# A change to a kernel

A Trainium2 kernel in raw Bass. Each change is traced through the code before it is run; then its result is given, and at the end why.

## The inputs

From the reference program:

~~~python
D_MODEL = 1024
BATCH = 1
SEQ = 256
DEPTH = 2
GRID_W = 64
CTX_LEN = 256
N_HEADS = 8
N_KV_HEADS = 2
HEAD_DIM = 128
Q_PER_KV = N_HEADS // N_KV_HEADS
ROPE_THETA = 10000.0
Q_BLOCK = 128
GLA_HEADS = 4
GLA_DK = D_MODEL // 2 // GLA_HEADS
GLA_DV = D_MODEL // GLA_HEADS
GLA_RANK = 16
GLA_TAU = 16.0
GLA_CHUNK = 64
CONV_CH = D_MODEL
CONV_WIDTH = 31
D_FF = -(-8 * D_MODEL // (3 * 256)) * 256
ALPHA = (2.0 * DEPTH) ** 0.25
BETA = (8.0 * DEPTH) ** -0.25
NORM_EPS = 1e-6
ATT_Q = N_HEADS * HEAD_DIM
ATT_KV = N_KV_HEADS * HEAD_DIM
GLA_K = GLA_HEADS * GLA_DK
GLA_V = GLA_HEADS * GLA_DV
N_BRANCH = 3
MEM_SPLITS = (ATT_KV, ATT_KV, GLA_K, GLA_V, 2 * GLA_RANK)
REST_SPLITS = (ATT_Q, GLA_K, GLA_V, 2 * CONV_CH, N_BRANCH * D_MODEL)
MEM_COLS = sum(MEM_SPLITS)
IN_COLS = MEM_COLS + sum(REST_SPLITS)
D_MIX = D_MODEL
N_MIXERS = 4
D_GROUP = D_MIX // N_MIXERS
MLA_HEADS = 4
MLA_Q_RANK = D_MODEL // 4
MLA_KV_RANK = D_MODEL // 8
MLA_NOPE = 64
MLA_ROPE = 32
CONV_WIDTH_2 = 3
def setup_inputs(seed=0):
    out = dict(first_inputs(seed))
    for name, value in second_inputs(seed + 1).items():
        if name != "x":
            out[name + "_2"] = value
    return out
def setup_inputs(seed=0):
    import zlib
    import numpy as np
    out = dict(_drawn_inputs(seed))
    spreads = {}
    factors = {'ctx': 4.276,
     'c_ctx': 3.286,
     'b_ada': 3.908,
     'q_norm': 38.585,
     'k_norm': 40.969,
     'gla_w_a2': 8.0,
     'gla_b_a': 5.518,
     'gla_norm': 58.639,
     'conv_b_dw': 8.0,
     'conv_ln_g': 35.425,
     'conv_ln_b': 30.262,
     'mla_q_norm_2': 3.652}
    for name, (base, spread) in spreads.items():
        noise = np.random.default_rng([zlib.crc32(name.encode()), seed]).standard_normal(out[name].shape)
        drawn = base * np.exp(spread * noise) if base else spread * noise
        out[name] = jnp.asarray(drawn.astype(out[name].dtype))
    for name, factor in factors.items():
        out[name] = (out[name] * factor).astype(out[name].dtype)
    return out
~~~

## The kernel

This version passes the check below. Parts that the changes do not touch are left out, as marked.

~~~python
import concourse.bass as bass
import numpy as np
from concourse import mybir
from concourse.alu_op_type import AluOpType as ALU
from contextlib import ExitStack
P = 128
D = 1024
KC = D // P
S = 256
QT = S // P
CTX, LAT = 0, 1
DEPTH = 2
EPS = 1e-6
ALPHA = (2.0 * DEPTH) ** 0.25
HEADS, KVH, DH = 8, 2, 128
GH, GDK, GDV, RANK, TAU = 4, 128, 256, 16, 16.0
# ... lines 17 to 20 left out
HALF = FC // 2
# ... lines 22 to 30 left out
TILES = 8
SLOTS = 3
PIECES = 4
ADA_CHUNKS = 6 * D // P
ADA_FIRST = 2 * D // P
# ... lines 36 to 59 left out
GLR = 32 + RANK
# ... lines 61 to 64 left out
        self.of = {}
    def up(self, name, k=1):
        self.of[name] = self.of.get(name, 0) + k
        return self.of[name]
    def at(self, name):
        return self.of.get(name, 0)
def spread(units, steps):
    return [[u for k, u in enumerate(units) if k * steps // len(units) == j] for j in range(steps)]
def ada_units(l, s, stage):
    counts = {(0, CTX): (14, 3, 8, 4, 3), (0, LAT): (12, 0, 12, 0, 3), (1, LAT): (14, 0, 4, 0, 3)}[l, s]
    first = ADA_FIRST if s == CTX else 27 if l else 0
    at = first + sum(counts[:stage])
    return [("ada", (max(l, s), c)) for c in range(at, at + counts[stage])]
GLA_STAGE, HEAD_STAGE, ATT_STAGE, OUT_STAGE, NORM_STAGE = range(5)
def woven(a, b):
# ... lines 80 to 85 stand in the diff
    return dict(zip((0, 2, 4), ada_units(l, s, HEAD_STAGE)))
def attention_fill(l, s):
    return woven([("go", c) for c in range(5, KC)] + [("gc", c) for c in range(KC)], ada_units(l, s, ATT_STAGE))
def gla_fill(l, s):
# ... lines 90 to 95 left out
PASSES = [(l, s) for l in range(DEPTH) for s in (CTX, LAT)]
# ... lines 97 to 100 left out
STATE_UNITS = [(kind, 2 * d + k) for d in range(2) for kind in ("kt", "st") for k in range(2)]
MEMORY_UNITS = [("kg", 2), ("kg", 3)] + [("vg", c) for c in range(GH)]
def gla_steps(l, s):
    steps = spread(gla_fill(l, s), STEPS)
    if s == CTX:
        for k, u in enumerate(STATE_UNITS):
            steps[HAT_STEP + 5 + k // 2].append(u)
    return steps
ADA_LATER = [u for l, s in PASSES if whole(l, s)
# ... lines 110 to 116 stand in the diff
    ACT = mybir.ActivationFunctionType
    AXX = mybir.AxisListType.X
    with ExitStack() as ctx:
        def sb(name, shape, dt=F32):
            return ctx.enter_context(nc.sbuf_tensor(name, shape, dt))
        def sem(name):
            return ctx.enter_context(nc.semaphore(name))
# ... lines 124 to 129 left out
        with nc.sbuf_tensor("s_f32", [P, 2 * HALF, S], F32) as s_f32:
# ... lines 131 to 134 left out
        with (nc.sbuf_tensor("below_a_hi", [P, 16 * S], F32), nc.sbuf_tensor("a_hi", [P, HEADS, S], F32R) as a_hi,
              nc.sbuf_tensor("below_a_lo", [P, 8 * S], F32), nc.sbuf_tensor("a_lo", [P, HEADS, S], F32R) as a_lo):
            pass
        arena = sb("arena", [P, 74 * S])
        arena1 = arena[:, 0:40 * S]
        arena2 = arena[:, 40 * S:72 * S]
        gate_buf = sb("gate_buf", [P, 2, S])
        y_buf = sb("y_buf", [P, 2, S])
# ... lines 143 to 145 left out
        vec1 = sb("vec1", [P, DEPTH, N_VEC1])
        vec2 = sb("vec2", [P, DEPTH * N_VEC2 + KC])
        cvec = sb("cvec", [P, KC, 2])
        a_raw = sb("a_raw", [P, KC, P])
        mod = sb("mod", [P, DEPTH, 48, 2])
# ... lines 151 to 156 left out
        def view(t, at, *shape):
            n = int(np.prod(shape))
            v = t[:, at:at + n]
            if len(shape) == 2:
                return v.rearrange("p (a b) -> p a b", a=shape[0])
            if len(shape) == 3:
                return v.rearrange("p (a b c) -> p a b c", a=shape[0], b=shape[1])
            if len(shape) == 4:
                return v.rearrange("p (a b c d) -> p a b c d", a=shape[0], b=shape[1], c=shape[2])
            return v
        K = view(arena, 0, KVH, 2 * S)
# ... lines 168 to 172 left out
        Z = view(arena, 32 * S, 2 * GH, S)
        DL = view(arena, 32 * S, 2, GH, S)
        B = view(arena, 40 * S, 2 * GH, S)
        A = view(arena, 48 * S, GH, QT, S)
        rbuf = s_f32[:, 0:KC, :]
        O = s_f32[:, HALF:HALF + KC, :]
        HAT = O.rearrange("p (h d) t -> p h d t", d=2)
        KT = [s_f32[:, at:at + 2, :].rearrange("p a (b k) -> p (a b) k", k=P) for at in (KC, HALF + KC)]
        Q = view(arena, 16 * S, HEADS, S)
        hsq = [view(arena, 48 * S, KVH, S)[:, c, :] for c in range(KVH)] + [view(arena, 32 * S, HEADS, S)[:, c, :] for c in range(HEADS)]
        hsq_memory = hsq[KVH:2 * KVH]
        gsq = view(arena, 40 * S, KC, S)
        gbuf = view(arena, 40 * S, KC, S)
        probs = view(arena, 48 * S, 2, 2 * S)
        probsT = view(arena, 52 * S, 2, 2 * QT, P)
        YP = view(arena, 56 * S, KC, S + 2 * PAD)
        glr = view(arena, 65 * S, S)
        CV = view(arena, 66 * S, KC, S)
        csq = view(arena, 48 * S, KC, S)
        W = view(arena, 40 * S, KC, S)
# ... lines 193 to 200 stand in the diff
        for name, shape in (("cq", (2, S)), ("ckv", (1, S)), ("kr", (1, S)), ("qh", (MH, S)), ("kh", (MH, S)),
                            ("vm", (QT, MH * MV)), ("gb", (2, S)), ("gc", (2, S)), ("uc", (2, S)), ("zp", (2, S + 2)),
                            ("up", (2, S + 16)), ("qs", (2, S)), ("ks", (1, S))):
            w2[name] = view(arena1, a, *shape)
            a += int(np.prod(shape))
        small2 = view(arena1, 40 * S - DEPTH * N_SMALL2, DEPTH, N_SMALL2)
        assert a <= 40 * S - DEPTH * N_SMALL2
        a = 0
        for name, shape in (("probs", (2, 2 * S)), ("probsT", (2, 2 * QT, P)), ("scores", (2, 2 * S)), ("p2", (2, S + 16)),
                            ("p4", (2, S + 16))):
            w2[name] = view(arena2, a, *shape)
            a += int(np.prod(shape))
        assert a + N_CONST2 <= 8192
        const2 = arena2[:, 8192 - N_CONST2:8192]
        w2["p8"] = view(arena2, 0, 2, S + 16)
        w2["p16"] = view(arena2, 1024, 2, S + 16)
        w2["pooled"] = view(arena2, 2048, 2, S)
# ... lines 218 to 223 stand in the diff
        def c2(name):
            at, n = CONST2[name]
            return const2[:, at:at + n]
        def v1(l, name, c=0):
            at = VEC1[name][0] + c
            return vec1[:, l, at:at + 1]
        def v2(l, name, c=0):
            at = l * N_VEC2 + VEC2[name][0] + c
            return vec2[:, at:at + 1]
# ... lines 233 to 245 stand in the diff
                 "sum_ready",
                 "x_ready", "r_ready",
                 "mean_done", "xc_ready", "sq_ready", "var_done", "std_ready",
# ... lines 249 to 254 left out
                 "og_ready", "dve_step", "act_step", "pooled_ready", "yb_ready", "fin_ready")
        sems = {name: sem(name) for name in NAMES}
        block = ctx.enter_context(nc.Block())
        class Place:
# ... lines 259 to 269 left out
            def up(self, name, k=1):
                return self.value(name, self.n.up(name, k))
# ... lines 272 to 281 left out
            def leave(self):
# ... lines 283 to 287 left out
                self.split += self.split - self.first[1]
                self.tile += self.tile - self.first[0]
                self.tile_done = self.tile
        PARAMS = 16 * 6
        @block.sync
        def _(sp):
# ... lines 294 to 301 stand in the diff
            sp.dma_start(wglr[:, :], glr_in).then_inc(sems["params"], 16)
            sp.dma_start(wa2[:, :, :], a2_in).then_inc(sems["params"], 16)
            sp.dma_start(stage[:, :, :], mask_in).then_inc(sems["params"], 16)
            sp.dma_start(vec2[:, :], vec2_in).then_inc(sems["params"], 16)
            sp.dma_start(X[:, :, S:2 * S], xt_in[:, :, S:2 * S]).then_inc(sems["params"], 16)
            with sp.Fori(1, LOADS // SLOTS) as i:
                for s in range(SLOTS):
                    sp.wait_ge(sems["lo_ready"], i * SLOTS + (s + 1 - SLOTS))
                    sp.dma_start(w_raw[:, s, :], stream[bass.ds(i * SLOTS + s, 1)].rearrange("a p n -> p (a n)")
                                 ).then_inc(landed[s], 16)
            sp.wait_ge(sems["fin_ready"], 1)
            sp.dma_start(out, W[:, :, :]).then_inc(sems["stored"], 16)
            sp.wait_ge(sems["stored"], 16)
        ffn_at = []
        @block.tensor
        def _(pe):
# ... lines 318 to 330 left out
            def bank():
                c = n.up("lin_done")
                if c > 4:
                    pe.wait_ge(sems["lin_evac"], at.value("lin_evac", c - 4))
                return at.next_bank()
            def done(mm):
                mm.then_inc(sems["lin_done"], 1)
            def dense(hi, lo, ready=None, kcs=KC):
                o = bank()[:, 0:S]
                for k in range(kcs):
                    whi, wlo, first = weight()
# ... lines 342 to 347 left out
            def dense_together(chunks, ready):
                banks, start = [bank() for _ in range(chunks)], at.tile
                for k in range(KC):
                    pe.wait_ge(sems[ready[0]], at.value(ready[0], ready[1] + k + 1))
                    for c, o in enumerate(banks):
                        at.tile = start + c * KC + k
                        whi, wlo, first = weight()
# ... lines 355 to 358 left out
                        if k == KC - 1:
                            done(mm)
            def token_major():
                banks = [bank(), bank()]
                for k in range(KC):
                    whi, wlo, first = weight(2)
                    for tt, o in enumerate(banks):
                        xhi, xlo = h_hi[:, k, tt * P:(tt + 1) * P], h_lo[:, k, tt * P:(tt + 1) * P]
                        mm = pe.matmul(o[:, 0:2 * P], xhi, whi, start=k == 0, stop=False)
                        used(mm, first and tt == 0)
                        pe.matmul(o[:, 0:2 * P], xhi, wlo, start=False, stop=False)
# ... lines 370 to 390 stand in the diff
                    dense(h_hi, h_lo)
                elif kind == "go":
                    dense(s_hi, s_lo, ("s_ready", n.at("s_ready") - KC))
                elif kind == "vg":
                    token_major()
                elif kind == "kt":
                    d, kt = divmod(c, QT)
                    if c == 0:
                        pe.wait_ge(sems["hat_ready"], at.up("hat_ready", 2))
                    o = bank()
                    for h in range(GH):
                        mm = pe.transpose(o[:, h * P:(h + 1) * P], HAT[:, h, d, kt * P:(kt + 1) * P], c1("ident"))
                    done(mm)
                elif kind == "st":
                    pe.wait_ge(sems["lin_evac"], at.value("lin_evac", n.at("lin_done")))
                    o = bank()
                    for k in range(2):
                        d, h = divmod(2 * c + k, GH)
                        for kt in range(QT):
                            mm = pe.matmul(o[:, k * GDV:(k + 1) * GDV], KT[kt][:, h, :],
                                           VG[:, kt, h * GDV:(h + 1) * GDV], start=kt == 0, stop=kt == QT - 1)
                    done(mm)
                elif kind == "glr":
                    o = bank()
                    for k in range(KC):
                        a = (l * KC + k) * GLR
                        pe.matmul(o[0:GLR, 0:S], wglr_hi[:, a:a + GLR], h_hi[:, k, :], start=k == 0, stop=False)
                        pe.matmul(o[0:GLR, 0:S], wglr_hi[:, a:a + GLR], h_lo[:, k, :], start=False, stop=False)
                        mm = pe.matmul(o[0:GLR, 0:S], wglr_lo[:, a:a + GLR], h_hi[:, k, :], start=False, stop=k == KC - 1)
                    done(mm)
                elif kind == "ada":
                    ada(c)
# ... lines 423 to 448 left out
            def rotate(heads, j, q0, r0):
# ... lines 450 to 452 left out
                pe.matmul(aux[3 * (j % 2)][:, 0:S], c1("rot"), heads[j][0], start=True, stop=True).then_inc(sems["rot_done"], 1)
            def attention(items, p_tile, pt_tile, fill, run):
                def scores(j):
                    qs, keys, _, _ = items[j]
# ... lines 457 to 469 left out
                def values(j):
                    qs, _, vs, rows = items[j]
# ... lines 472 to 494 left out
            def sum_to_mean():
                pe.matmul(aux[0][:, 0:S], c1("mean1024"), std[:, 1, :], start=True, stop=True).then_inc(sems["mean_done"], 1)
            def feed_forward():
                h0 = n.at("h_ready") - KC
                ffn_at.append(at.tile // TILES)
                with pe.Fori(0, 2) as i:
                    at.enter(i)
                    pe.wait_ge(sems["lin_evac"], at.value("lin_evac", n.at("lin_done")))
# ... lines 503 to 521 left out
            def gla(l, s):
                fill = gla_steps(l, s)
                a0 = n.at("a_copied")
                for j in range(STEPS):
# ... lines 526 to 537 left out
                    elif j < STEPS - 1:
                        for kt in range(QT):
                            for h in range(GH):
                                part = DL[:, j % 2, h, kt * P:(kt + 1) * P]
# ... lines 542 to 566 left out
            def gla_memory(l, s):
                pe.wait_ge(sems["lin_evac"], at.value("lin_evac", n.at("lin_done")))
# ... lines 569 to 595 left out
            pe.wait_ge(sems["x_landed"], 2 * 16)
            for turn, (l, s) in enumerate(PASSES):
                    full = whole(l, s)
                    x = X[:, :, s * S:(s + 1) * S]
                    ready = "h_ready", n.at("h_ready")
# ... lines 601 to 609 stand in the diff
                        dense_together(KVH, ready)
                        pe.wait_ge(sems["sum_ready"], n.at("sum_ready"))
                        sum_to_mean()
                        token_major()
# ... lines 614 to 617 left out
                        head_rows([("head128", c, hsq_memory[c]) for _, c in heads])
# ... lines 619 to 637 left out
                    pe.wait_ge(sems["lin_evac"], at.value("lin_evac", low_rank))
# ... lines 639 to 722 left out
            pe.wait_ge(sems["b2_landed"], 32)
            for l in range(DEPTH):
# ... lines 725 to 731 left out
                for c in range(12):
                    dense(h_hi, h_lo)
                    if c == 3:
# ... lines 735 to 738 left out
                        pe.matmul(aux[1][:, 0:S], c1("mean128"), y_buf[:, 0, :], start=True, stop=True).then_inc(sems["var_done"], 1)
# ... lines 740 to 764 left out
                pe.wait_ge(sems["lin_evac"], at.value("lin_evac", n.at("lin_done")))
# ... lines 766 to 807 left out
        def _(pool):
            def low_parts(first, last, pieces):
                def one(load, slot):
                    for q in range(pieces):
                        if q * 2 % pieces == 0:
                            pool.wait_ge(sems["hi_ready"], load * 2 + (1 if q * 2 < pieces and pieces > 1 else 2))
                        part = slice(q * TILES * P // pieces, (q + 1) * TILES * P // pieces)
                        ins = pool.tensor_tensor(w_lo[:, slot, part], w_raw[:, slot, part], w_hi[:, slot, part].bitcast(F32), ALU.subtract)
                    ins.then_inc(sems["lo_ready"], 1)
# ... lines 817 to 820 left out
            done = 0
            for load in ffn_at:
                first = load // SLOTS * SLOTS
                low_parts(done, first, PIECES)
                done = first + 6 * HALF
# ... lines 826 to 828 left out
        def _(act):
            at = Place()
            n = at.n
            def split_to(load):
                while at.split < load:
# ... lines 834 to 836 left out
                    add = 16 * (turn + 1)
                    act.wait_ge(landed[slot], add if at.turn is None else at.turn * (16 * HALF) + add)
                    if m - SLOTS >= at.tile_done // TILES:
                        act.wait_ge(sems["w_used"], at.value("w_used", m - SLOTS + 1))
                    for part in (slice(0, TILES * P // 2), slice(TILES * P // 2, TILES * P)):
                        act.activation(w_hi[:, slot, part], w_raw[:, slot, part], ACT.Copy).then_inc(sems["hi_ready"], 1)
            def arrived(tiles=KC):
                at.tile += tiles
                if tiles:
                    split_to((at.tile - 1) // TILES + SLOTS)
                act.wait_ge(sems["lin_done"], at.up("lin_done"))
                at.tile_done = at.tile
                n.up("lin_evac")
                return at.next_bank()
            def moved(ins):
                ins.then_inc(sems["lin_evac"], 1)
                split_to(at.tile // TILES + SLOTS)
            def step(ins):
                ins.then_inc(sems["act_step"], 1)
# ... lines 856 to 958 left out
            def attention(items, scale, p_tile, pt_tile, high, fill, run):
                def soft(j):
                    groups, _, sink, _ = items[j]
                    act.wait_ge(sems["nb_ready"], at.up("nb_ready"))
                    w = 2 * S // groups
                    st = small[:, j % 2, :]
# ... lines 965 to 968 left out
                    for g in range(groups):
                        ins = act.activation(p_tile[:, j % 2, g * w:(g + 1) * w], src[:, g * w:(g + 1) * w], ACT.Exp,
                                             scale=1.0 if scale is None else scale, bias=st[:, 2 + g:3 + g],
                                             accum_out=st[:, 4 + g:5 + g])
                    ins.then_inc(sems["p_ready"], 1)
                    n.up("p_ready")
                def move_probs(j):
                    act.wait_ge(sems["pt_done"], at.up("pt_done"))
                    act.activation(pt_tile[:, j % 2, :, :], aux[2][:, :].rearrange("p (a b) -> p a b", b=P), ACT.Copy).then_inc(sems["pt_ready"], 1)
                    n.up("pt_ready")
                def move_output(j):
                    groups, place, _, rows = items[j]
                    act.wait_ge(sems["o_done"], at.up("o_done"))
                    act.activation(place, aux[3][rows[0]:rows[1], 0:groups * P], ACT.Copy).then_inc(sems["o_hi" if high else "o_ready"], 1)
# ... lines 983 to 994 left out
                            run(u)
                if high:
                    n.up("o_ready", len(items))
            ada_moved = []
# ... lines 999 to 1007 stand in the diff
                    moved(act.activation(KG[:, c, :], arrived()[:, 0:S], ACT.Copy))
                elif kind == "qg":
                    moved(act.activation(QG[:, c, :], arrived()[:, 0:S], ACT.Copy, scale=float(GDK) ** -0.5))
                elif kind == "glr":
                    moved(act.activation(glr[0:GLR, :], arrived(0)[0:GLR, 0:S], ACT.Copy))
                elif kind == "vg":
                    for tt in range(QT):
                        o = arrived()
                        moved(act.activation(VG[:, tt, 2 * P * c:2 * P * (c + 1)], o[:, 0:2 * P], ACT.Copy))
                elif kind == "go":
                    o = arrived()
                    buffered(c, "m_ready") if c else n.up("m_ready", KC)
                    moved(act.activation(y_buf[:, c % 2, :], o[:, 0:S], ACT.Copy))
                elif kind == "r":
                    moved(act.activation(rbuf[:, c, :], arrived()[:, 0:S], ACT.Copy))
                elif kind == "gg":
                    moved(act.activation(M[:, c, :], arrived()[:, 0:S], ACT.Copy))
                elif kind == "gc":
                    moved(act.activation(gbuf[:, c, :], arrived()[:, 0:S], ACT.Copy))
                elif kind == "kt":
                    d, kt = divmod(c, QT)
                    moved(act.activation(KT[kt], arrived(0)[:, :].rearrange("p (h k) -> p h k", h=GH), ACT.Copy))
                elif kind == "st":
                    d, h = divmod(2 * c, GH)
                    moved(act.activation(state[:, d, h:h + 2, :], arrived(0)[:, :].rearrange("p (h e) -> p h e", h=2), ACT.Copy))
                elif kind == "ada":
                    ada(*c)
            def hat(s, d):
                act.wait_ge(sems["hat_diff"], at.up("hat_diff"))
                act.activation(HAT[:, :, d, :], HAT[:, :, d, :] if s == CTX else B[:, d * GH:(d + 1) * GH, :], ACT.Exp,
                               scale=1.0 / TAU).then_inc(sems["hat_exp"], 1)
                n.up("hat_exp")
            def gates(l):
                for j in range(4):
                    o = arrived(0)
                    for k in range(2):
                        ins = act.activation(Z[:, 2 * j + k, :], o[:, k * S:(k + 1) * S], ACT.Identity,
                                             bias=v1(l, "gla_b_a", 2 * j + k))
                    moved(ins)
            def softplus(l, beside):
                act.wait_ge(sems["lin_evac"], n.at("lin_evac"))
# ... lines 1049 to 1055 left out
            def gla(l, s):
                fill = gla_steps(l, s)
                for j in range(STEPS):
                    if j < STEPS - 1:
                        act.wait_ge(sems["diff_ready"], at.up("diff_ready"))
                        act.activation(DL[:, j % 2], DL[:, j % 2], ACT.Exp, scale=1.0 / TAU).then_inc(sems["lev_exp"], 1)
# ... lines 1062 to 1066 left out
                act.wait_ge(sems["lin_evac"], n.at("lin_evac"))
# ... lines 1068 to 1070 left out
                for h in range(GH):
                    o = arrived(0)
                    moved(act.activation(O[:, 2 * h:2 * h + 2, :], o[:, :].rearrange("p (c t) -> p c t", c=2), ACT.Copy))
                    act.wait_ge(sems["lin_evac"], n.at("lin_evac"))
                    ins = act.activation(gsq[:, 2 * h:2 * h + 2, :], O[:, 2 * h:2 * h + 2, :], ACT.Square)
                ins.then_inc(sems["sq_ready"], 1)
                n.up("sq_ready")
            def gla_memory(l, s):
# ... lines 1079 to 1086 left out
                for u in STATE_UNITS:
                    if u == ("st", 0):
                        root(aux[1])
                    unit(l, u)
            def head(c, t, square=hsq):
                moved(act.activation(t, arrived()[:, 0:S], ACT.Copy))
                act.wait_ge(sems["lin_evac"], at.now("lin_evac"))
                return act.activation(square[c], t, ACT.Square)
            def values(s):
                for tt in range(QT):
                    o = arrived()
# ... lines 1098 to 1109 stand in the diff
                    full = whole(l, s)
                    x = X[:, :, s * S:(s + 1) * S]
                    if turn == 0:
                        modulated(l, s, 0, first_modulation)
                    else:
                        high_parts(lambda c: mod[:, l, c, s:s + 1], early, "early_ready")
# ... lines 1116 to 1118 left out
                    if not full:
                        warm()
                        squares(early, M, "xc_ready")
                        for c in range(KVH):
                            ins = head(c, K[:, c, s * S:(s + 1) * S], hsq_memory)
                        ins.then_inc(sems["sq_ready"], 1)
# ... lines 1125 to 1160 left out
                    for c in range(HEADS):
                        ins = head(KVH + c, Q[:, c, :])
# ... lines 1163 to 1166 left out
                    ins.then_inc(sems["sq_ready"], 1)
# ... lines 1168 to 1180 left out
                    act.wait_ge(sems["lin_evac"], n.at("lin_evac"))
# ... lines 1182 to 1209 left out
                    if l == DEPTH - 1:
                        act.wait_ge(sems["r_ready"], n.at("r_ready"))
                        act.dma_start(const2, const2_in).then_inc(sems["b2_landed"], 16)
                        act.dma_start(small2, small2_in).then_inc(sems["b2_landed"], 16)
# ... lines 1214 to 1223 left out
            act.wait_ge(sems["b2_landed"], 32)
            for l in range(DEPTH):
# ... lines 1226 to 1237 left out
                act.wait_ge(sems["lin_evac"], n.at("lin_evac"))
                act.wait_ge(sems["r_ready"], n.at("r_ready"))
                act.activation(gate_buf[:, :, :], w2["cq"][:, :, :], ACT.Square).then_inc(sems["sq_ready"], 1)
                n.up("sq_ready")
                act.activation(y_buf[:, 0, :], w2["ckv"][:, 0, :], ACT.Square).then_inc(sems["sq_ready"], 1)
# ... lines 1243 to 1264 left out
                act.wait_ge(sems["lin_evac"], n.at("lin_evac"))
# ... lines 1266 to 1288 left out
        def _(dve):
            at = Place()
            n = at.n
            def step(ins):
                ins.then_inc(sems["dve_step"], 1)
                dve.wait_ge(sems["dve_step"], at.up("dve_step"))
            def over(t, k):
                return t.unsqueeze(1).broadcast_to([t.shape[0], k, t.shape[1]])
            def inverse(b, rows=P, slot=0, name="dve_step"):
# ... lines 1298 to 1302 left out
                dve.scalar_tensor_tensor(r, t, 1.5, r, ALU.add, ALU.mult).then_inc(sems[name], 1)
# ... lines 1304 to 1310 left out
            def scale_chunk(src, g, c, dst=W, name="t_ready"):
                dve.scalar_tensor_tensor(dst[:, c, :], src[:, c, :], g(c), rstd[:, :], ALU.mult, ALU.mult).then_inc(sems[name], 1)
                n.up(name)
            def low_part(c, shift, src=W, high=h_hi, lo=h_lo, name="h_ready"):
                dve.wait_ge(sems["hi_part"], at.up("hi_part"))
                hi = high[:, c, :].bitcast(F32)
                if shift:
                    dve.scalar_tensor_tensor(lo[:, c, :], src[:, c, :], shift(c), hi, ALU.add, ALU.subtract).then_inc(sems[name], 1)
# ... lines 1319 to 1352 left out
            def merge_chunk(c, gate, first=False):
# ... lines 1354 to 1356 left out
                else:
                    step(dve.tensor_tensor(y_buf[:, c % 2, :], gate, y_buf[:, c % 2, :], ALU.mult))
                    dve.tensor_tensor(M[:, c, :], M[:, c, :], y_buf[:, c % 2, :], ALU.add).then_inc(sems["m_ready"], 1)
                    n.up("m_ready")
            def residual(x, alpha, means, early=None):
                for c in range(KC):
                    dve.wait_ge(sems["lin_evac"], at.up("lin_evac"))
# ... lines 1364 to 1366 left out
                    if means and c >= 1:
                        dve.wait_ge(sems["r_ready"], at.now("r_ready"))
                        ins = dve.tensor_tensor(std[:, 1, :], std[:, 1, :] if c > 1 else x[:, 0, :], x[:, c, :], ALU.add)
                        if c < KC - 1:
                            step(ins)
                        else:
                            ins.then_inc(sems["sum_ready"], 1)
# ... lines 1374 to 1376 left out
            def feed_forward(x, scaled):
                a, _ = CONST1["alpha"]
                with dve.Fori(0, 2) as i:
                    at.enter(i, dve_step=2 * HALF + (KC - 2) * scaled)
                    for c in range(HALF):
                        dve.wait_ge(sems["lin_evac"], at.up("lin_evac", 2))
# ... lines 1383 to 1389 left out
            PARTS = 6
            CONV_PIECES, PIECE = KC // 2 * PARTS, (TAPS - 1) // PARTS
            def convolve(l, piece, y0):
                q, part = divmod(piece, PARTS)
                if part == 0:
                    dve.wait_ge(sems["y_ready"], y0 + 2 * q + 2)
                    for c in (2 * q, 2 * q + 1):
                        dve.tensor_scalar(CV[:, c, :], YP[:, c, 0:S], v1(l, "conv_w", c * TAPS), v1(l, "conv_b", c),
                                          ALU.mult, ALU.add).then_inc(sems["dve_step"], 1)
                        n.up("dve_step")
                for tap in range(1 + part * PIECE, 1 + (part + 1) * PIECE):
                    for c in (2 * q, 2 * q + 1):
                        dve.wait_ge(sems["dve_step"], n.at("dve_step") - 1)
                        dve.scalar_tensor_tensor(CV[:, c, :], YP[:, c, tap:tap + S], v1(l, "conv_w", c * TAPS + tap), CV[:, c, :],
                                                 ALU.mult, ALU.add).then_inc(sems["dve_step"], 1)
                        n.up("dve_step")
            def attention(items, scale, p_tile, high, fill, run):
                def top(j):
                    groups, bias, sink, qk_scale, _ = items[j]
                    dve.wait_ge(sems["s_done"], at.up("s_done"))
                    st = small[:, j % 2, :]
# ... lines 1411 to 1415 left out
                    if sink is not None:
                        dve.tensor_scalar(st[:, 2:2 + groups], st[:, 0:groups], sink, -1.0, ALU.max, ALU.mult).then_inc(sems["nb_ready"], 1)
                        n.up("nb_ready")
                    else:
                        dve.tensor_scalar(st[:, 2:2 + groups], st[:, 0:groups], -1.0 if scale is None else -scale, None, ALU.mult).then_inc(sems["nb_ready"], 1)
                        n.up("nb_ready")
                def normalise(j):
                    groups, _, sink, _, _ = items[j]
                    dve.wait_ge(sems["p_ready"], at.up("p_ready"))
                    w = 2 * S // groups
                    st = small[:, j % 2, :]
# ... lines 1427 to 1429 left out
                    for g in range(groups):
                        p = p_tile[:, j % 2, g * w:(g + 1) * w]
                        ins = dve.tensor_scalar(p, p, st[:, 6 + g:7 + g], None, ALU.mult)
                    ins.then_inc(sems["pn_ready"], 1)
# ... lines 1434 to 1449 left out
            pending = []
            def modulation():
                while pending:
                    l, c, _ = pending[0]
                    k = 1
                    while k < len(pending) and pending[k][:2] == (l, c + k) and (c + k) // KC == c // KC:
                        k += 1
                    dve.wait_ge(sems["lin_evac"], pending[k - 1][2])
                    m = mod[:, l, c:c + k, :]
                    b = vec1[:, l, VEC1["b_ada"][0] + c:VEC1["b_ada"][0] + c + k].unsqueeze(2).broadcast_to([P, k, 2])
                    one = 1.0 if c // KC in (1, 4) else 0.0
                    step(dve.scalar_tensor_tensor(m, m, one, b, ALU.add, ALU.add))
                    del pending[:k]
            def unit(l, u, y0=None):
                kind, c = u
                if kind == "conv":
                    convolve(l, c, y0)
                elif kind == "go":
                    dve.wait_ge(sems["lin_evac"], at.up("lin_evac"))
                    dve.tensor_tensor(M[:, c, :], M[:, c, :], y_buf[:, c % 2, :], ALU.mult).then_inc(sems["m_ready"], 1)
                    n.up("m_ready")
                else:
                    n.up("lin_evac", 2 if kind == "vg" else 1)
                    if kind == "ada":
                        pending.append((c[0], c[1], n.at("lin_evac")))
            def hat_differences(s, d):
                if s == CTX:
                    a = S - 1 if d == 0 else 0
                    b = B[:, d * GH:(d + 1) * GH, :]
                    ins = dve.tensor_tensor(HAT[:, :, d, :], b[:, :, a:a + 1].broadcast_to([P, GH, S]), b, ALU.subtract)
                else:
                    ins = dve.tensor_copy(small[:, 0, 13 + d:14 + d], B[:, 0, 0:1])
                ins.then_inc(sems["hat_diff"], 1)
                n.up("hat_diff")
            def hat_product(s, d):
                dve.wait_ge(sems["hat_exp"], at.up("hat_exp"))
                dve.tensor_tensor(HAT[:, :, d, :], HAT[:, :, d, :], KG if s == CTX else QG, ALU.mult).then_inc(sems["hat_ready"], 1)
                n.up("hat_ready")
            def scans():
                for d in range(2):
# ... lines 1490 to 1492 left out
                    for h in range(GH):
# ... lines 1494 to 1496 left out
                        ins = dve.tensor_tensor_scan(dst, src, src, 0.0, ALU.add, ALU.bypass)
                step(ins)
            def gla(l, s):
# ... lines 1500 to 1521 left out
                def decay(j):
# ... lines 1523 to 1528 left out
                    dve.tensor_tensor(dr, dr, qr if d == 0 else kr, ALU.mult).then_inc(sems["lev_ready"], 1)
                    n.up("lev_ready")
                def place(j):
# ... lines 1532 to 1539 left out
                    for kt in range(QT):
                        ins = dve.copy_predicated(A[:, :, kt, kt * P:(kt + 1) * P], over(masks[:, j - 2, :], GH),
                                                  pair[kt][:, :].rearrange("p (h q) -> p h q", h=GH))
                    ins.then_inc(sems["a_copied"], 1)
# ... lines 1544 to 1562 left out
            def gla_memory(l, s):
                n.up("lin_evac", 4 + len(MEMORY_UNITS[:2]))
# ... lines 1565 to 1570 left out
                for d in range(2):
                    hat_product(s, d)
                centre(X[:, :, S:2 * S], early)
                scaled(early, lambda k: mod[:, l, 8 + k, LAT:LAT + 1], "early_ready")
# ... lines 1575 to 1585 stand in the diff
                    full = whole(l, s)
                    x = X[:, :, s * S:(s + 1) * S]
                    if turn == 0:
                        modulated(l, x, s, 0, 8, first_modulation)
                    else:
                        for c in range(KC):
                            low_part(c, lambda c: mod[:, l, c, s:s + 1], early)
# ... lines 1593 to 1595 left out
                    def heads_normed(heads, beside):
                        base = n.at("qk_normed")
                        def normed(j):
                            t, name = heads[j]
                            dve.wait_ge(sems["spread_done"], at.up("spread_done"))
                            dve.scalar_tensor_tensor(t, t, v1(l, name), aux[1 + j % 2][:, 0:S], ALU.mult, ALU.mult).then_inc(sems["qk_normed"], 1)
                            n.up("qk_normed")
                        def rotated(j):
                            t, _ = heads[j]
# ... lines 1605 to 1608 left out
                            dve.tensor_tensor(t, t, tmp[:, :], ALU.add).then_inc(sems["qk_ready"], 1)
# ... lines 1610 to 1633 left out
                    for c in range(KC):
                        dve.wait_ge(sems["lin_evac"], at.up("lin_evac", 2))
                        y = YP[:, c, PAD:PAD + S]
                        dve.tensor_tensor(y, y, gate_buf[:, c % 2, :], ALU.mult).then_inc(sems["y_ready"], 1)
# ... lines 1638 to 1681 left out
                    dve.wait_ge(sems["dve_step"], at.now("dve_step"))
                    dve.tensor_copy(small[:, 0, 15:16], CV[:, 0, 0:1]).then_inc(sems["conv_done"], 1)
                    modulation()
                    for c in range(KC):
                        dve.wait_ge(sems["lin_evac"], at.up("lin_evac", 2))
# ... lines 1687 to 1702 left out
                    for c in range(KC):
                        dve.wait_ge(sems["lin_evac"], at.up("lin_evac"))
# ... lines 1705 to 1729 left out
            dve.wait_ge(sems["b2_landed"], 32)
# ... lines 1731 to 1733 left out
            for l in range(DEPTH):
# ... lines 1735 to 1738 left out
                for c in range(2):
                    ins = dve.scalar_tensor_tensor(w2["cq"][:, c, :], w2["cq"][:, c, :], v2(l, "q_norm", c), rstd[:, :], ALU.mult, ALU.mult)
                ins.then_inc(sems["qk_normed"], 1)
# ... lines 1742 to 1744 left out
                dve.scalar_tensor_tensor(w2["ckv"][:, 0, :], w2["ckv"][:, 0, :], v2(l, "kv_norm"), rstd[:, :], ALU.mult, ALU.mult).then_inc(sems["qk_normed"], 1)
                n.up("qk_normed")
                dve.wait_ge(sems["lin_evac"], at.up("lin_evac", 9))
# ... lines 1748 to 1754 left out
                for i, window in enumerate(POOLS):
                    c, r = i // 2, 64 * (i % 2)
                    ins = dve.tensor_tensor(w2["pooled"][r:r + 64, c, :], w2[f"p{window}"][r:r + 64, c, 16:], ic[r:r + 64, c, :], ALU.mult)
# ... lines 1758 to 1760 left out
                dve.wait_ge(sems["lin_evac"], at.up("lin_evac", 4))
# ... lines 1762 to 1767 left out
                dve.tensor_tensor(w2["mx"][:, 2:4, :], w2["uc"][:, :, :], w2["gb"][:, :, :], ALU.mult).then_inc(sems["yb_ready"], 1)
                n.up("yb_ready")
                cos, sin = c2("cos"), c2("sin")
                dve.wait_ge(sems["lin_evac"], at.up("lin_evac", 3 + 2 * MH + 2))
# ... lines 1772 to 1775 left out
                dve.tensor_tensor(w2["kh"][NOPE:QK, :, :], over(kr, MH), over(tmp[NOPE:QK, :], MH), ALU.add).then_inc(sems["qk_ready"], 1)
                n.up("qk_ready")
                dve.wait_ge(sems["qk_ready"], at.now("qk_ready"))
                for h in range(MH):
# ... lines 1780 to 1783 left out
                    dve.tensor_tensor(q, q, t, ALU.add).then_inc(sems["qk_ready"], 1)
# ... lines 1785 to 1798 left out
                for c in range(KC):
                    g, y = c // 2, w2["mx"][:, c, :]
                    dve.scalar_tensor_tensor(y, y, v2(l, "mix_norm", c), aux[1 + g // 2][:, g % 2 * S:g % 2 * S + S],
                                             ALU.mult, ALU.mult).then_inc(sems["t_ready"], 1)
# ... lines 1803 to 1811 left out
            for c in range(KC):
                g = vec2[:, DEPTH * N_VEC2 + c:DEPTH * N_VEC2 + c + 1]
                ins = dve.scalar_tensor_tensor(W[:, c, :], x[:, c, :], g, rstd[:, :], ALU.mult, ALU.mult)
            ins.then_inc(sems["fin_ready"], 1)
            n.up("fin_ready")
def tiles(w):
    k, m = w.shape
    return w.reshape(k // P, P, m // P, P).transpose(2, 0, 1, 3)
def token_tiles(w):
    k, m = w.shape
    return w.reshape(k // P, P, m // P, P).transpose(0, 2, 1, 3).reshape(-1, P, P)
def paired(a, b):
# ... lines 1824 to 1830 stand in the diff
        parts += [both[i * HALF:(i + 1) * HALF], tiles(down[i * cut:(i + 1) * cut])]
    return parts
def first_stack_tiles(layers):
    parts = []
    none = np.zeros((2 * GH, 0, P, P), np.float32)
    for l, w in enumerate(layers):
        k, v, kg, vg, _, q, qg, r, ca, cg, g_att, g_gla, g_conv = np.split(
            w["w_in"], np.cumsum([256, 256, 512, 1024, 32, 1024, 512, 1024, 1024, 1024, 1024, 1024]), axis=1)
        chunks = {"go": tiles(w["w_gla_o"]), "r": tiles(r), "gg": tiles(g_gla), "gc": tiles(g_conv), "kt": none, "st": none,
                  "vg": [token_tiles(vg[:, j * 2 * P:(j + 1) * 2 * P]) for j in range(GH)]}
        def unit(kind, c):
            return none[0] if kind == "ada" else chunks[kind][c]
# ... lines 1843 to 1855 left out
    cq, ckv, kr, gb, gc, uc, up, qs, ks, vs = np.split(
        w["w_in"], np.cumsum([256, 128, 32, 256, 256, 256, 256, 256, 128]), axis=1)
# ... lines 1858 to 1913 left out
def kernel(**x):
# ... lines 1915 to 1918 left out
    layers = [{k: x[k][l] for k in ("w_ada", "w_in", "w_conv_o", "w_att_o", "w_gla_o", "w_out", "w_ff_gate", "w_ff_up", "w_ff_down")}
              for l in range(DEPTH)]
    stream, glrs, vec1, a2 = first_stack_tiles(layers), [], [], np.zeros((GLR, DEPTH, GH * GDK), np.float32)
# ... lines 1922 to 1933 left out
    for l in range(DEPTH):
        stream += second_stack_tiles({"w_in": x["w_in_2"][l], "w_o": x["w_o_2"][l], "w_gate_up": x["w_gate_up_2"][l], "w_down": x["w_down_2"][l]})
# ... lines 1936 to 1941 left out
        small2.append(np.concatenate([x["w_uq_2"][l].reshape(2, P, -1).transpose(1, 0, 2).reshape(P, -1), x["w_ukv_2"][l],
                                      pool.reshape(P, -1)], 1))
    vec2.append(columns(x["final_norm_2"]))
    stream.append(np.zeros(((LOADS - USED) * TILES, P, P), np.float32))
# ... lines 1946 to 1951 stand in the diff
        "vec1": np.stack(vec1, 1),
        "vec2": np.concatenate(vec2, 1),
        "w_glr": np.concatenate(glrs, 1),
        "w_a2": a2,
        "const1": const1, "const2": const2,
        "small2": np.stack(small2, 1),
# ... lines 1958 to 1967 left out
~~~

## The check

Each version is built for the chip and then run in the instruction-level simulator with its race detector on. The run must end, and the outputs must be finite and agree with the reference within bounds. A version can fail by a data race, a semaphore race, a deadlock, NaN or inf, wrong values, a read of memory that it has not written, or a refusal by the build. The simulator fills memory that was never written with NaN and refuses most reads of bytes that still belong to an earlier tile.

## Change 1, to the kernel above

~~~diff
--- before.py
+++ after.py
@@ -80,6 +80,7 @@
     n = max(len(a), len(b))
     return [u for k in range(n) for x in (a, b) for u in x[k * len(x) // n:(k + 1) * len(x) // n]]
 FIRST_UNITS = [("ada", (0, c)) for c in range(ADA_FIRST)]
+FIRST_GROUPS = [(0, 4), (4, 4), (8, 4), (12, 2), (14, 2)]
 def head_fill():
     return {2: ("go", 1), 4: ("go", 2), 6: ("go", 3), 8: ("go", 4)}
 def key_fill(l, s):
@@ -110,7 +111,7 @@
              for u in [u for u in gla_fill(l, s) if u[0] == "ada"] + ada_units(l, s, HEAD_STAGE)
              + [u for u in attention_fill(l, s) if u[0] == "ada"] + ada_units(l, s, OUT_STAGE) + norm_fill(l, s)]
 assert sorted(u[1] for u in FIRST_UNITS + ADA_LATER) == [(l, c) for l in range(DEPTH) for c in range(ADA_CHUNKS)]
-def program(nc, stream, ada_in, xt_in, cvec_in, vec1_in, vec2_in, glr_in, a2_in, const1_in, const2_in, small2_in, mask_in, out):
+def program(nc, stream, first_in, ada_in, xt_in, cvec_in, vec1_in, vec2_in, glr_in, a2_in, const1_in, const2_in, small2_in, mask_in, out):
     F32 = mybir.dt.float32
     F32R = mybir.dt.float32r
     U8 = mybir.dt.uint8
@@ -193,8 +194,9 @@
         early = view(arena, 48 * S, KC, S)
         stage = view(arena, 56 * S, N_MASK, P)
         wglr = view(arena, 64 * S, DEPTH * KC * GLR)
-        a_first = [view(arena, 4 * S * c, KC, P) for c in (*range(10), 12)]
-        a_first += [s_f32[:, 4 * c:4 * c + 4, :].rearrange("p a (b m) -> p (a b) m", m=P) for c in range(5)]
+        a_first = [view(arena, 0, KC, 4 * P), view(arena, 16 * S, KC, 4 * P),
+                   s_f32[:, 0:16, :].rearrange("p (k a) m -> p k (a m)", k=KC),
+                   view(arena, 32 * S, KC, 2 * P), view(arena, 48 * S, KC, 2 * P)]
         assert KC * (S + 2 * PAD) <= 9 * S and N_MASK * P <= 8 * S
         a = 0
         w2 = {}
@@ -218,6 +220,7 @@
         w2["vs"] = M[:, 0, :].rearrange("p (a b) -> p a b", a=QT)
         w2["vf"] = M[:, 1, :]
         w2["mx"] = X[:, :, 0:S]
+        first_parts = [t[:, :, :].rearrange("p a b -> p (a b)") for t in (gate_buf, y_buf)]
         def c1(name):
             at, n = CONST1[name]
             return const1[:, at:at + n]
@@ -233,13 +236,13 @@
         lin = [ctx.enter_context(nc.psum_tensor(f"lin{i}", [P, 512], F32)) for i in range(4)]
         aux = [ctx.enter_context(nc.psum_tensor(f"aux{i}", [P, 512], F32)) for i in range(4)]
         landed = [sem(f"landed{i}") for i in range(SLOTS)]
-        first_landed = [sem(f"first_landed{i}") for i in range(4)]
+        first_landed = [sem(f"first_landed{i}") for i in range(len(FIRST_GROUPS))]
         NAMES = ("hi_ready",
                  "lo_ready",
                  "w_used",
                  "lin_done",
                  "lin_evac",
-                 "params", "c_landed", "ada_landed", "x_landed", "b2_landed", "stored",
+                 "params", "c_landed", "ada_landed", "part_ready", "x_landed", "b2_landed", "stored",
                  "c_ready",
                  "glr_split",
                  "silu_ready",
@@ -294,8 +297,8 @@
             sp.dma_start(cvec[:, :, :], cvec_in).then_inc(sems["c_landed"], 16)
             sp.dma_start(X[:, :, 0:S], xt_in[:, :, 0:S]).then_inc(sems["x_landed"], 16)
             sp.dma_start(const1[:, :], const1_in).then_inc(sems["x_landed"], 16)
-            for c in range(ADA_FIRST):
-                sp.dma_start(a_first[c], ada_in[c]).then_inc(first_landed[c // 4], 16)
+            for g, (c, k) in enumerate(FIRST_GROUPS):
+                sp.dma_start(a_first[g], first_in[:, :, c * P:(c + k) * P]).then_inc(first_landed[g], 16)
             for s in range(SLOTS):
                 sp.dma_start(w_raw[:, s, :], stream[s]).then_inc(landed[s], 16)
             sp.dma_start(vec1[:, :, :], vec1_in).then_inc(sems["params"], 16)
@@ -370,21 +373,24 @@
                         mm = pe.matmul(o[:, 0:2 * P], xlo, whi, start=False, stop=k == KC - 1)
                         if k == KC - 1:
                             done(mm)
-            ada_done = {}
+            ada_done = []
             def ada(unit):
-                k0 = len(ada_done)
-                ada_done[unit] = k0
-                if k0 < ADA_FIRST:
-                    w = a_first[k0]
-                    if k0 % 4 == 0:
-                        pe.wait_ge(first_landed[k0 // 4], 4 * 16)
-                else:
-                    w = a_raw
-                    pe.wait_ge(sems["ada_landed"], 16 * (k0 - ADA_FIRST + 1))
+                ada_done.append(unit)
+                pe.wait_ge(sems["ada_landed"], 16 * len(ada_done))
                 o = bank()
                 for k in range(KC):
-                    mm = pe.matmul(o[:, 0:2], w[:, k, :], cvec[:, k, :], start=k == 0, stop=k == KC - 1)
+                    mm = pe.matmul(o[:, 0:2], a_raw[:, k, :], cvec[:, k, :], start=k == 0, stop=k == KC - 1)
                 done(mm)
+            def first_sums():
+                for g, (_, k) in enumerate(FIRST_GROUPS):
+                    pe.wait_ge(sems["part_ready"], 2 * g + 2)
+                    o = bank()
+                    for c in range(k):
+                        for st, part in enumerate(first_parts):
+                            at_col = 2 * c + st
+                            mm = pe.matmul(o[:, at_col:at_col + 1], part[:, c * P:(c + 1) * P], c1("mean1024")[:, 0:1],
+                                           start=True, stop=True)
+                    done(mm)
             def unit(l, s, u):
                 kind, c = u
                 if kind in ("kg", "qg", "r", "gg", "gc"):
@@ -601,9 +607,8 @@
                     norm_left = turn > 0 and whole(*PASSES[turn - 1])
                     if turn == 0:
                         layernorm(x)
+                        first_sums()
                         pe.wait_ge(sems["c_ready"], at.up("c_ready"))
-                        for u in FIRST_UNITS:
-                            unit(l, s, u)
                         pe.wait_ge(sems["glr_split"], at.up("glr_split", 2))
                     n.up("h_ready", KC)
                     if not full:
@@ -999,9 +1004,8 @@
             def ada(l, c):
                 moved(act.activation(mod[:, l, c, :], arrived(0)[:, 0:2], ACT.Copy))
                 ada_moved.append((l, c))
-                following = len(ada_moved) - ADA_FIRST
-                if 0 < following < len(ADA_LATER):
-                    act.dma_start(a_raw[:, :, :], ada_in[ADA_FIRST + following]).then_inc(sems["ada_landed"], 16)
+                if len(ada_moved) < len(ADA_LATER):
+                    act.dma_start(a_raw[:, :, :], ada_in[len(ada_moved)]).then_inc(sems["ada_landed"], 16)
             def unit(l, u):
                 kind, c = u
                 if kind == "kg":
@@ -1098,12 +1102,13 @@
                     moved(act.activation(V[:, s * QT + tt, :], o[:, 0:KVH * DH], ACT.Copy))
             act.wait_ge(sems["c_landed"], 16)
             act.activation(cvec[:, :, :], cvec[:, :, :], ACT.Silu).then_inc(sems["c_ready"], 1)
-            act.dma_start(a_raw[:, :, :], ada_in[ADA_FIRST]).then_inc(sems["ada_landed"], 16)
+            act.dma_start(a_raw[:, :, :], ada_in[0]).then_inc(sems["ada_landed"], 16)
             split_to(SLOTS)
             act.wait_ge(sems["x_landed"], 2 * 16)
             def first_modulation():
-                for u in FIRST_UNITS:
-                    unit(0, u)
+                for c, k in FIRST_GROUPS:
+                    moved(act.activation(mod[:, 0, c:c + k, :], arrived(0)[:, 0:2 * k].rearrange("p (c s) -> p c s", s=2), ACT.Copy,
+                                         scale=float(D)))
                 act.wait_ge(sems["params"], PARAMS)
                 act.activation(wglr_hi[:, :], wglr[:, :], ACT.Copy).then_inc(sems["glr_split"], 1)
             for turn, (l, s) in enumerate(PASSES):
@@ -1575,11 +1580,29 @@
                 modulation()
                 n.up("lin_evac", len(STATE_UNITS))
             def first_modulation():
+                dve.wait_ge(sems["c_ready"], 1)
+                for g, (c, k) in enumerate(FIRST_GROUPS):
+                    dve.wait_ge(first_landed[g], 16)
+                    if g:
+                        dve.wait_ge(sems["lin_evac"], n.at("lin_evac"))
+                    for kc in range(KC):
+                        for st, part in enumerate(first_parts):
+                            w, by = a_first[g][:, kc, :], cvec[:, kc, st:st + 1]
+                            if kc == 0:
+                                ins = dve.tensor_scalar(part[:, 0:k * P], w, by, None, ALU.mult)
+                            else:
+                                dve.wait_ge(sems["dve_step"], n.at("dve_step") - (1 if kc < KC - 1 or st == 0 else 0))
+                                ins = dve.scalar_tensor_tensor(part[:, 0:k * P], w, by, part[:, 0:k * P], ALU.mult, ALU.add)
+                            if kc < KC - 1:
+                                ins.then_inc(sems["dve_step"], 1)
+                                n.up("dve_step")
+                            else:
+                                ins.then_inc(sems["part_ready"], 1)
+                    n.up("lin_evac")
+                    pending.extend((0, c + i, n.at("lin_evac")) for i in range(k))
+                modulation()
                 dve.wait_ge(sems["params"], PARAMS)
                 step(dve.tensor_copy(masks[:, :, :], stage[:, :, :]))
-                for u in FIRST_UNITS:
-                    unit(0, u)
-                modulation()
                 dve.wait_ge(sems["glr_split"], at.up("glr_split"))
                 dve.tensor_tensor(wglr_lo[:, :], wglr[:, :], wglr_hi[:, :].bitcast(F32), ALU.subtract).then_inc(sems["glr_split"], 1)
             for turn, (l, s) in enumerate(PASSES):
@@ -1824,7 +1847,7 @@
     return np.stack([tiles(a), tiles(b)], 1)
 def ada_tiles(layers):
     both = [tiles(w["w_ada"]).reshape(ADA_CHUNKS, KC, P, P).transpose(0, 2, 1, 3) for w in layers]
-    return np.stack([both[l][c] for _, (l, c) in FIRST_UNITS + ADA_LATER])
+    return np.stack([both[l][c] for _, (l, c) in ADA_LATER])
 def half_tiles(gate, up, down):
     both, parts, cut = paired(gate, up), [], HALF * P
     for i in range(2):
@@ -1946,6 +1969,7 @@
     both = np.concatenate([x["ctx"][0], x["x"][0]], 0)
     arrays = {
         "stream": np.concatenate(stream).reshape(LOADS, TILES, P, P).transpose(0, 2, 1, 3).reshape(LOADS, P, TILES * P),
+        "first": layers[0]["w_ada"][:, 0:ADA_FIRST * P].reshape(KC, P, ADA_FIRST * P).transpose(1, 0, 2),
         "ada": ada_tiles(layers),
         "tokens": both.T.reshape(KC, P, 2 * S).transpose(1, 0, 2),
         "cvec": np.stack([x["c_ctx"], x["c"][0]], 1).reshape(KC, P, 2).transpose(1, 0, 2),
~~~

### Trace

1. The hunks in order.
 - `FIRST_GROUPS` is added: chunks (0,4), (4,4), (8,4), (12,2), (14,2), 16 in all.
 - `program` takes `first_in` between `stream` and `ada_in`.
 - `a_first` becomes five views: arena 0 to 16S, 16S to 32S, s_f32 rows 0 to 15, arena 32S to 40S and 48S to 56S.
 - `first_parts` is flat views of gate_buf and y_buf, 512 columns each.
 - `first_landed` becomes five semaphores; `part_ready` is new.
 - SP issues five DMAs instead of sixteen.
 - PE: `ada` uses only a_raw; `first_sums` is new; it is called after `layernorm(x)` and before the `c_ready` wait.
 - ACT: `ada` refill indices change; the first load is ada_in[0]; `first_modulation` evacuates five banks with scale 1024.
 - DVE: `first_modulation` builds the partial products; `modulation()` moves before the masks copy.
 - Host: `ada_tiles` drops FIRST_UNITS; "first" is added between "stream" and "ada".

2. Shapes. `view(arena, 0, KC, 4 * P)` is 8 × 512 = 4096 = 16S columns, so group 0 covers 0 to 16S and group 1 16S to 32S. Group 3 is 8 × 256 = 2048 = 8S, 32S to 40S; group 4 is 48S to 56S. For group 2, s_f32[:, 0:16, :] with `"p (k a) m -> p k (a m)"` at k = 8 gives a = 2 and 512 columns; that merge is contiguous. The DMA source is `first_in[:, :, c * P:(c + k) * P]`, [128, 8, 128k], matching each. s_f32 has 2·HALF rows; the old code used rows 0 to 19, so 16 fit.

3. Do the regions collide with live data? `early` is 48S to 56S, group 4's place. In turn 0, `modulated(...)` is used rather than `early`. The old list had `view(arena, 4 * S * 12, ...)`, 48S to 52S, only; 52S to 56S is new. `W` spans 40S to 48S, `stage` lies within 56S to 64S, `wglr` 64S onward. Tiles overlapping 52S to 56S are `early`, `csq`, `A`, `hsq`, `probsT` and, in the second stack, `p2` and `p4`; `CV` is 66S to 74S, outside. In turn 0 the layernorm before first_modulation could use a square buffer. The later call `squares(early, M, "xc_ready")` uses M as the destination. The turn-0 destination sits in `modulated`, unprinted. It receives `x`, and `W` is the default of `scale_chunk`; M's definition is left out. Old a_first chunks 10, 11 and 13 to 15 lived in s_f32, and 40S to 48S was skipped for W; 52S to 56S was skipped because the list had no further need, or because something lives there. With 16 chunks, ten in 0 to 40S, one at 48S and five in s_f32, the author left 52S out although index 13 was available. Does the layernorm use 52S to 56S? No printed line places M or another temporary of that layernorm there.

4. M can be bounded: A is 48S to 52S... A is `GH, QT, S` = 8 × 256 = 8S, so 48S to 56S. K is at 0 for 4S. In the memory phase M could be in 4S to 32S or a separate tensor. `w2["vs"] = M[:, 0, :]` coexists with arena1 (0 to 40S) and arena2 (40S to 72S) contents, so M is probably outside both. Nothing printed makes 52S to 56S live in turn 0 while `first_modulation` runs.

5. Semaphores of the DMAs. Each `first_landed[g]` takes one DMA of 16; DVE waits for 16 on each before reading, so a full count means landed. PE no longer reads a_first, so PE needs no wait there. Later writers of those arena bytes: K, V and similar by ACT after h_ready. ACT's first evacuation of group g waits `lin_done`, which follows part_ready from DVE, which is after DVE has read a_first[g]. Later `h_ready` follows DVE's own program too. Closed by `ins.then_inc(sems["part_ready"], 1)` on the last readers.

6. DVE counts. For g = 0, kc = 0: two `tensor_scalar`, each incrementing dve_step; n.at goes from N to N+2. kc = 1, st = 0 waits N+1, the st = 0 product; then n.at is N+3. st = 1 waits N+2, the st = 1 product. So each op waits for its own predecessor two back. At kc = 7, st = 0: n.at = N+14; subtracts 1, giving N+13, which is the kc = 6, st = 0 op. st = 1: `kc < KC - 1 or st == 0` is false, subtract 0, N+14, the kc = 6, st = 1 op. Right. Can dve_step reach N+13 by different increments? All come from DVE, in order on a strict FIFO queue. `convolve` uses the same pattern.

7. Is `at.up` versus `n.up` on dve_step consistent? n is at.n and outside a loop `n.at` is the raw count; DVE's `first_modulation` in turn 0 is before every DVE Fori, so raw values are right. The `modulation()` step then waits `at.up("dve_step")`, which includes these counts.

8. part_ready: two per group, and PE waits 2g+2. The two increments complete in order. DVE's next group overwrites `first_parts` after `dve.wait_ge(sems["lin_evac"], n.at("lin_evac"))`. At g = 1, n.at is 1, so group 0's evacuation is done, hence its matmuls: ACT waited `lin_done`. The matmuls complete in program order, so done on the last covers all. No overwrite race.

9. Is lin_evac in step among engines? DVE: `n.up("lin_evac")` once per group, five. ACT: `arrived(0)` ups lin_done and lin_evac once per group, five. PE: `bank()` ups lin_done once per group. Group 4 is count 5, c > 4, waits lin_evac 1. Were there earlier lin counts before turn 0? None printed; the old path had FIRST_UNITS first too.

10. Deadlock question: ACT reaches first_modulation inside `modulated(l, s, 0, first_modulation)`; DVE's inside its own; where each calls it is unprinted. PE runs `layernorm(x)` entirely, then `first_sums`. The old DVE call waited on lin_evac for all FIRST_UNITS, which needed PE past layernorm and its units, and ACT's callback; the new wait also needs PE past layernorm and ACT's callback, and DVE now also feeds PE. If DVE's callback came before DVE supplied something PE's layernorm needs, the old callback's `modulation()` would also have waited on PE past layernorm: the same cycle. Likewise ACT's: old ACT waited for PE's lin_done after layernorm. If ACT's callback precedes ACT work that DVE needs before its own callback, the new code has ACT waiting on DVE's part_ready. Old: ACT's callback waited for PE, with PE past layernorm, and for `params`. PE past layernorm requires the variance matmul, and DVE's remaining work before the callback may be rstd (`inverse`), which may need ACT's `std_ready` square root. If ACT's sqrt followed its callback, a cycle would arise; its usual place is directly after var_done inside normalisation. Those lines are left out.

11. `wait_ge(sems["c_ready"], 1)` on DVE: the ACT Silu increments c_ready early, before split_to. `c_ready` is waited by PE later as `at.up`, value 1. Closed. cvec read by DVE is [P,1] fp32, same quadrant. Both `part` views are SBUF fp32, both inputs starting at partition 0.

12. Matmul: stationary `part[:, c*P:(c+1)*P]` fp32 [128,128], moving `c1("mean1024")[:, 0:1]`, output [128,1] at column 2c+st. c1's constant is a 128-wide block, 1/1024; the `sum_to_mean` use multiplies by it as stationary, so all entries are 1/1024. Result per output column m: Σp part[p, m]/1024; ACT's scale 1024 restores it. 1/1024 is a power of two, so exact. `start=True` for each one-column matmul clears the bank's bits but overwrites only its own columns; data of earlier columns stays. `stop=True` each; no accumulation is pending. Is c1 fp32 rather than fp32r? `pe.matmul(aux[0], c1("mean1024"), std[:, 1, :])` pairs it with std; if std is F32 both match. const1 is loaded by plain DMA from SP and serves `pe.transpose(..., HAT, c1("ident"))`, where HAT is F32. Consistent with F32. PE waits x_landed for const1 at the start.

13. gate_buf and y_buf in turn 0: used before this by layernorm? Printed uses are "go", gate chunks, merge and convolution, all later. `y_buf` is written by ACT in later units after PE lin_done, hence after first_sums. gate_buf is `[P, 2, S]`, 512 columns, so 4P fits.

14. ACT evacuation: `mod[:, 0, c:c + k, :]` [128,k,2] from [128,2k] rearranged. `moved` calls split_to(at.tile // TILES + SLOTS), with at.tile 0: SLOTS loads, already done. The old ADA unit did the same.

15. DVE `modulation()`: pending entries merge across k while in one KC-sized row: chunks 0 to 7, then 8 to 15; each waits lin_evac at `pending[k - 1][2]`. That is 2, then 5. It reads `vec1` b_ada, which is a `params` DMA! The old order was `dve.wait_ge(sems["params"], PARAMS)`, masks, units, `modulation()`. The new order is `modulation()` then `dve.wait_ge(sems["params"], PARAMS)`. `sp.dma_start(vec1[:, :, :], vec1_in).then_inc(sems["params"], 16)` raises only `params`, so nothing visible orders DVE's read of vec1 with that DMA. Is another wait implied? ACT waits PARAMS only after its five evacuations, and its `glr_split` increment comes after; DVE's wait for glr_split also follows modulation. lin_evac 5 precedes ACT's params wait. PE waits x_landed only. Nothing closes it. Could earlier turn-0 layernorm wait for params? The layernorm's centring needs no vec1; the unprinted part would make the wait kept here redundant, and the wait standing first in the old callback indicates it was the first.

16. The unordered read. vec1's DMA is issued on SP after the five first_in loads and three stream loads. first_landed 4 reaching 16 says nothing about the later vec1 load. The simulator's race detector sees a DMA write of vec1 against a DVE read with no semaphore between. If the load is also late, the bytes are still NaN; timing then decides between an uninitialised read and the race report.

17. Remaining places. `ada`: first ada_in[0], refills 1 to len−1; PE waits 16·len(ada_done), first 16. Host list matches ADA_LATER. a_raw refill follows `arrived`, so PE has finished it. `FIRST_UNITS` remains for the assertion. The host's "first" is [1024, 2048] to [8,128,2048] to [128,8,2048], row kc·128+p, matching cvec's `reshape(KC, P, 2)`. Dict order matches the parameters.

18. Weighing. One fault is certain in the printed code: vec1 is read by `modulation()` before any wait on `params`. As an unordered DMA write against a DVE read, the forecast is a data race. Timing could instead show it as an uninitialised read, but the missing order holds on every schedule.

Verdict before the run: it fails with a data race (chance of passing: 6 in 100).

### Result

The version failed with a data race.

~~~text
RaceCondition: Single-core race (core 0)
READ(vec1) without proper synchronization with prior op WRITE(vec1) that updates params to 16, but this READ only waited on params >= 0. The prior op is SDMA packets on HWDGE queue of SP (qSPDynamicHW) engines 0,1,2,3,4,5,6,7,8,9,10,11,12,13,14,15 (#11 on engine 0).
Prior Instruction I-63 :  SP DMACopy out=[dt.float32@vec1_set:[[728, 128], [1, 728]]] in=[dt.float32@in_vec1_set:[[728, 128], [1, 728]]] queue=qSPDynamicHW mode=Copy oob_is_err=True cce_op=AluOpType.bypass single_packet=False ant_dge_precooked=True  update:S[params]+=16
Current Instruction I-25006 : DVE TensorScalarPtr wait:S[lin_evac]>=2 out=[dt.float32@mod_set:[[192, 128], [1, 16]]] in=[dt.float32@mod_set:[[192, 128], [1, 16]], 0, dt.float32@vec1_set:[[728, 128], [1, 8], [0, 2]]] op0=AluOpType.add reverse0=False op1=AluOpType.add reverse1=False apply_transpose=False is_tensor_scalar_addr=False is_scalar_tensor_tensor=True is_tensor_tensor_scan=False negate_second_output=False  update:S[dve_step]++1
~~~

## Trying a fix

Step 15 found it: I-25006 is the first addition in `modulation()`, holding only `lin_evac` 2, and reads `vec1` against I-63, whose load raises only `params`. A repair needs DVE's `PARAMS` wait ahead of that call; the other printed reorderings leave no parameter read unguarded.

~~~diff
--- before.py
+++ after.py
@@ -1601,6 +1601,6 @@
                     n.up("lin_evac")
                     pending.extend((0, c + i, n.at("lin_evac")) for i in range(k))
+                dve.wait_ge(sems["params"], PARAMS)
                 modulation()
-                dve.wait_ge(sems["params"], PARAMS)
                 step(dve.tensor_copy(masks[:, :, :], stage[:, :, :]))
                 dve.wait_ge(sems["glr_split"], at.up("glr_split"))
~~~

The full `PARAMS` count covers all six parameter loads, so both `vec1` additions and the later `stage` copy follow them. SP issues these loads before its loop, so the earlier wait adds no visible cycle, and no count changes. The five groups' products already stand ahead of the reported instruction. What remains is a hidden reuse of 52S to 56S in left-out lines, or a later value fault; neither shows in the printed code. Chance of passing: 88 in 100.

The patched version passed the check.

The run confirms that the race is gone and that no later fault shows in the simulator; the patched version was not run on a chip. The patch cures the fault and keeps the grouped sums. It gives up overlap of `modulation()` with the other five DMAs on `params`; a semaphore of its own for `vec1` would keep it.

## Why change 1 failed

The deciding rule is in the Trainium skill's DMA page: only a DMA's full completion count shows that its data has landed. Before the change, DVE's `PARAMS` wait stood first in `first_modulation`, ahead of `modulation()`, and so protected the bias read.

A chip would be exposed too: the read could take stale biases into `mod`, since no wait orders it after the load. Not run.

The trace in hindsight. The forecast was right, by the right cause. Step 15 decided it.

Step 3 is false in "Tiles overlapping 52S to 56S are `early`, `csq`, `A`, `hsq`": `hsq` covers 48S to 50S and 32S to 40S. It is also false in "Old a_first chunks 10, 11 and 13 to 15 lived in s_f32": chunk 10 was the view at 48S, and chunks 11 to 15 lived in `s_f32`. Step 13's "Printed uses are" list leaves out the later squares into `gate_buf` and `y_buf` for the second stack; they change nothing there.

Steps 3, 4 and 10, step 12's dtype of `c1`, and step 15's remark that centring needs no `vec1` rested on left-out lines or guesses. The patched version's pass settles for the simulator whether the wider use of 48S to 56S and the callback order are safe. It does not show what the left-out lines hold.

To carry over. When a change moves a call ahead of a semaphore wait, list every buffer that the call reads, helper bodies included, and check that each one's last write is still ordered before the read. For a DMA, a wait on its own semaphore must be for its full count; on a semaphore shared by several DMAs that are issued with no wait between them, as on `params`, that is the sum over all of them.
